# A change to a kernel

A Trainium2 kernel in Tile. Each change is traced through the code before it is run; then its result is given, and at the end why.

## The inputs

From the reference program:

~~~python
D_MODEL = 1024
BATCH = 1
SEQ = 256
DEPTH = 1
HEAD_DIM = 64
SB_HEADS = 8
DIL_GROUPS = ((128, 1), (512, 4), (2048, 16))
DIL_HEADS_PER_GROUP = 4
N_DIL_GROUPS = len(DIL_GROUPS)
DIL_HEADS = DIL_HEADS_PER_GROUP * N_DIL_GROUPS
SB_WIDTH = SB_HEADS * HEAD_DIM
DIL_WIDTH = DIL_HEADS * HEAD_DIM
DIL_OUT_WIDTH = DIL_HEADS_PER_GROUP * HEAD_DIM
IN_COLS = 3 * SB_WIDTH + 3 * DIL_WIDTH + 2 * D_MODEL
Q_BLOCK = 128
ROPE_THETA = 10000.0
PEER_HEADS = 8
PEER_NKEYS = 128
PEER_EXPERTS = PEER_NKEYS * PEER_NKEYS
PEER_QDIM = 256
PEER_HALF = PEER_QDIM // 2
PEER_TOPK = 16
PEER_TOKEN_CHUNK = 128
N_MOD = 6
EPS = 1e-6
PLE_DIM = 256
SGU_CHUNK = 128
SGU_GROUPS = 8
SGU_WIDTH = D_MODEL
SGU_GROUP_DIM = SGU_WIDTH // SGU_GROUPS
ATT_HEADS = 16
ATT_WIDTH = ATT_HEADS * HEAD_DIM
MOBA_BLOCK = 256
MOBA_TOPK = 3
Q_CHUNK = 64
REL_BUCKETS = 32
REL_MAX_DIST = 1024
D_FF = 4 * D_MODEL
SPLITS = (SGU_WIDTH, SGU_WIDTH, ATT_WIDTH, ATT_WIDTH, ATT_WIDTH, D_MODEL, D_MODEL)
def setup_inputs(seed=0):
    out = dict(first_inputs(seed))
    for name, value in second_inputs(seed + 1).items():
        if name != "x":
            out[name + "_2"] = value
    return out
def setup_inputs(seed=0):
    import zlib
    import numpy as np
    out = dict(_drawn_inputs(seed))
    spreads = {}
    factors = {'b_ada': 5.446,
     'g_mix': 8.0,
     'g_ffn': 6.124,
     'ln_v_g_2': 4.943,
     'ln_v_b_2': 8.0,
     'norm_ple_g_2': 26.278}
    for name, (base, spread) in spreads.items():
        noise = np.random.default_rng([zlib.crc32(name.encode()), seed]).standard_normal(out[name].shape)
        drawn = base * np.exp(spread * noise) if base else spread * noise
        out[name] = __import__('jax').numpy.asarray(drawn.astype(out[name].dtype))
    for name, factor in factors.items():
        out[name] = (out[name] * factor).astype(out[name].dtype)
    return out
~~~

## The kernel

This version passes the check below. Parts that the changes do not touch are left out, as marked.

~~~python
import math
from contextlib import ExitStack
import numpy as np
import concourse.bass as bass
import concourse.tile as tile
from concourse import mybir
from concourse._compat import with_exitstack
F32 = mybir.dt.float32
F32R = mybir.dt.float32r
F16 = mybir.dt.float16
U32 = mybir.dt.uint32
AF = mybir.ActivationFunctionType
OP = mybir.AluOpType
# ... lines 14 to 16 left out
P = 128
T = 256
D = 1024
KD = D // P
EPS = 1e-6
NEG = -1e30
SET_EXP, SET_LN, SET_GELU = 0, 6, 11
VEC = {n: i for i, n in enumerate(
# ... lines 25 to 34 left out
GROUP = 32
TB = 16
WSCALE = 2.0 ** 14
class Stream:
    def __init__(self, nc, raw, hl, items):
        self.nc, self.raw, self.hl, self.items = nc, raw, hl, items
        self.tiles = {}
# ... lines 42 to 44 left out
        self.lo_pool = 0.0
# ... lines 46 to 50 left out
            t = self.raw.tile([P, 2048], F32, name="wraw")
# ... lines 52 to 54 left out
    def process(self):
        nc = self.nc
        kind, _, fn = self.items[self.nproc]
        t = self.tiles.pop(self.nproc)
        if kind == "w":
# ... lines 60 to 62 left out
            self.lo_acc += self.lo_pool
# ... lines 64 to 73 left out
    def next(self, name):
# ... lines 75 to 77 left out
        assert got == name, (got, name)
        self.taken += 1
        return hi, lo
    def ahead(self, n):
        while len(self.ready) < self.taken + n and self.nproc < len(self.items):
            self.process()
    def until(self, pred):
        while not pred():
            self.process()
@with_exitstack
def block_kernel(ctx: ExitStack, tc: tile.TileContext, A, out, tap=lambda *a: None):
    nc = tc.nc
    ctx.enter_context(tc.manual_schedule())
    const = ctx.enter_context(tc.tile_pool(name="const", bufs=1))
    raw = ctx.enter_context(tc.tile_pool(name="raw", bufs=RAW_BUFS))
    hlp = ctx.enter_context(tc.tile_pool(name="hl", bufs=HL_BUFS))
    psA = ctx.enter_context(tc.tile_pool(name="psA", bufs=2, space=PSUM))
    dram = ctx.enter_context(tc.tile_pool(name="dram", bufs=1, space=DRAM))
    table = [None]
    def act_set(i):
        if table[0] != i:
            nc.scalar.add_instruction(mybir.InstLoadActFuncSet(
                name=nc.get_next_instruction_name(), ins=[], outs=[], act_func_set_id=i))
            table[0] = i
# ... lines 102 to 117 left out
    act_set(SET_EXP)
    nc.scalar.activation(scol, col("c", 0, KD), AF.Tanh, scale=0.5)
    nc.vector.scalar_tensor_tensor(scol, scol, 1.0, col("c", 0, KD), op0=OP.add, op1=OP.mult)
    nc.vector.tensor_scalar(scol, scol, 0.5, None, op0=OP.mult)
    SH1, SC1, GT1, SH2, SC2, GT2 = (i * KD for i in range(6))
    ada_done = [0] * 6
    hpool = ctx.enter_context(tc.tile_pool(name="hpool", bufs=1))
    adap = ExitStack()
    adps = adap.enter_context(tc.tile_pool(name="adps", bufs=1, space=PSUM))
    ap_pool = adap.enter_context(tc.tile_pool(name="adap", bufs=1))
    acc = ap_pool.tile([P, D], F32, name="adacc")
    acc0 = [acc, ap_pool.tile([P, D], F32, name="adacc2")]
    def ada_step(part, kk):
        def fn(t):
            acc = acc0[part % 2]
            for k in (2 * kk, 2 * kk + 1):
                w = t[:, (k % 2) * D:(k % 2 + 1) * D]
                if k == 0:
                    nc.vector.tensor_scalar(acc, w, scol[:, 0:1], None, op0=OP.mult)
                else:
                    nc.vector.scalar_tensor_tensor(acc, w, scol[:, k:k + 1], acc, op0=OP.mult, op1=OP.add)
# ... lines 139 to 144 left out
    def total(part, acc):
        ps = []
        def fn():
# ... lines 148 to 160 left out
            if part == 1:
                nc.vector.tensor_scalar(gsc[:, 0:KD], m, 1.0, None, op0=OP.add)
            if part == 2:
                nc.vector.tensor_scalar(m, m, 0.5, None, op0=OP.mult)
            if part == 4:
                nc.vector.scalar_tensor_tensor(gsc[:, KD:], m, 1.0, col("g_ffn", 0, KD), op0=OP.add, op1=OP.mult)
# ... lines 167 to 170 left out
    def add(name, n):
# ... lines 172 to 175 left out
    add("w_in", 19)
    add("sbo", 2)
    for i in range(19, 23):
        add_at("w_in", i)
    add("dilo", 1)
    add("w_out", 4)
    add("pq", 8)
# ... lines 183 to 189 left out
    add("w_in2", 28)
    add("w_out2", 4)
# ... lines 192 to 196 left out
    add("ple", 1)
    add("gate", 4)
    items = ada[:8]
    rest = ada[8:]
    for i, m in enumerate(mains):
        items.append(m)
        if rest and (i < 4 or i > 11):
            items.append(rest.pop(0))
    ws = Stream(nc, raw, hlp, items)
    spread = dram.tile([16, P, 384], F32, name="spread")
    def rel_table(rp):
        if True:
            rb = rp.tile([32, 16], F32, name="rb")
            nc.gpsimd.dma_start(rb, A["rel"])
            oh = rp.tile([32, 2, 384], F32, name="ohr")
            nc.gpsimd.dma_start(oh, A["ohrel"])
            ps = psA.tile([P, 2, T], F32, name="mm")
            pv = ps.rearrange("p a b -> p (a b)")
            nc.tensor.matmul(pv[:16, 0:384], rb, oh[:, 0, :], start=True, stop=True)
            v = rp.tile([16, 384], F32, name="relv")
            nc.vector.tensor_add(v, pv[:16, 0:384], oh[:16, 1, :])
            relrow = dram.tile([16, 384], F32, name="relrow")
            nc.gpsimd.dma_start(relrow, v)
            return [lambda i=i: nc.gpsimd.dma_start(
                spread[4 * i:4 * i + 4], bass.AP(tensor=relrow.tensor, offset=relrow.offset + 4 * i * 384,
                                                 ap=[[384, 4], [0, P], [1, 384]])) for i in range(4)]
    def mm3(ps, pairs):
        n = len(pairs)
        for i, (lh, ll, rh, rl) in enumerate(pairs):
            nc.tensor.matmul(ps, lh, rh, start=i == 0, stop=False)
            nc.tensor.matmul(ps, lh, rl, start=False, stop=False)
            nc.tensor.matmul(ps, ll, rh, start=False, stop=i == n - 1)
    def mm3k(ps, pairs_of):
        for k in range(KD):
            for j in range(2):
                (lh, ll, rh, rl) = pairs_of(j, k)
# ... lines 233 to 239 stand in the diff
        res = []
        for j in range(0, nt, 2):
            ps = psA.tile([P, 2, T], F32, name="mm")
            if by_k:
                mm3k(ps, lambda jj, k: (hv[:, k, jj * P:(jj + 1) * P], lv[:, k, jj * P:(jj + 1) * P],
# ... lines 245 to 256 stand in the diff
        ps = psA.tile([P, 2, T], F32, name="mm")
        if by_k:
            mm3k(ps, lambda tt, k: (h[0][:, k, tt * P:(tt + 1) * P], h[1][:, k, tt * P:(tt + 1) * P],
# ... lines 260 to 265 stand in the diff
    def accumulate(acc, hi, lo, ah, al, first, last):
        hv, lv = (x.rearrange("p (i d) -> p i d", i=2) for x in (hi, lo))
        for d, i in ([(d, i) for d in range(8) for i in range(2)] if last else
                     [(d, i) for i in range(2) for d in range(8)]):
            ps = acc[d // 2][:, d % 2, :]
            c = slice(d * P, (d + 1) * P)
            nc.tensor.matmul(ps, hv[:, i, c], ah[:, i, :], start=first and i == 0 and d % 2 == 0, stop=False,
                             skip_group_check=True)
            nc.tensor.matmul(ps, hv[:, i, c], al[:, i, :], start=False, stop=False, skip_group_check=True)
            nc.tensor.matmul(ps, lv[:, i, c], ah[:, i, :], start=False, stop=last and i == 1, skip_group_check=True)
    def split(pool, src, shape, tag, bufs=None):
        kw = {} if bufs is None else {"bufs": bufs}
        hi = pool.tile(shape, F32R, name=tag + "h", **kw)
        lo = pool.tile(shape, F32R, name=tag + "l", **kw)
        nc.scalar.copy(hi, src)
        nc.vector.tensor_sub(lo, src, hi)
        return hi, lo
    def open_pool(name, bufs, **kw):
        return tc.tile_pool(name=name, bufs=bufs, reuse_waits="tile", **kw)
    def squares(pool, src, scale=None):
        sq = pool.tile([P, 2, T], F32, name="sq")
        if scale is None:
            nc.scalar.activation(sq, src, AF.Square)
        else:
            for j in range(2):
                nc.scalar.activation(sq[:, j, :], src[:, j, :], AF.Square, scale=scale[:, j:j + 1])
        return sq
    def ssum2(ps, a, b, first, last):
        for j in range(2):
            nc.tensor.matmul(ps[:, 0, :], ones, a[:, j, :], start=first and j == 0, stop=last and j == 1,
                             skip_group_check=True)
            nc.tensor.matmul(ps[:, 1, :], ones, b[:, j, :], start=False, stop=last and j == 1, skip_group_check=True)
    def ssum(ps, sq, first, last):
        for j in range(2):
            nc.tensor.matmul(ps, ones, sq[:, j, :], start=first and j == 0, stop=last and j == 1)
    rv = const.tile([P, 2, T], F32, name="rv")
    rA, rB = rv[:, 0, :], rv[:, 1, :]
    def rsqrt(pool, v, r):
        act_set(SET_LN)
        y = pool.tile([P, T], F32, name="ny")
        nc.scalar.activation(y, v, AF.Ln)
        nc.scalar.activation(y, y, AF.Exp, scale=-0.5)
        t = pool.tile([P, T], F32, name="nt")
        nc.vector.tensor_mul(t, y, y)
        nc.vector.tensor_mul(t, t, v)
        nc.vector.tensor_scalar(t, t, -0.5, 1.5, op0=OP.mult, op1=OP.add)
        nc.vector.tensor_mul(r, y, t)
    def rstd(pool, ps, r):
        v = pool.tile([P, T], F32, name="nv")
        nc.vector.tensor_scalar(v, ps, 1.0 / D, EPS, op0=OP.mult, op1=OP.add)
        rsqrt(pool, v, r)
    def new_h():
        return hpool.tile([P, KD, T], F32R, name="hh"), hpool.tile([P, KD, T], F32R, name="hlo")
    def scaled(h, k, src, g):
        nc.scalar.activation(h[0][:, k, :], src[:, k, :], AF.Identity, scale=g[:, k:k + 1])
        nc.vector.scalar_tensor_tensor(h[1][:, k, :], src[:, k, :], g[:, k:k + 1], h[0][:, k, :],
                                       op0=OP.mult, op1=OP.subtract)
    def block1():
        es = ExitStack()
        with open_pool("np", 1) as np_, open_pool("psN", 1, space=PSUM) as psN, \
                open_pool("npq", 2) as nq:
            ps = psN.tile([P, T], F32, name="ssq")
            for j in range(0, KD, 2):
                ssum(ps, squares(nq, xT[:, j:j + 2, :]), j == 0, j == KD - 2)
            rstd(np_, ps, rA)
            xn = np_.tile([P, KD, T], F32, name="xn")
            for k in range(KD):
                nc.vector.scalar_tensor_tensor(xn[:, k, :], xT[:, k, :], col("g_mix", k), rA, op0=OP.mult, op1=OP.mult)
            while ws.nproc < 8:
                ws.process()
            while later:
                for f in list(later):
                    f()
            ws.lo_pool = 1.0
            ws.ahead(1)
            ws.lo_pool = 0.0
            h = new_h()
            for k in range(KD + 1):
                if k < KD:
                    nc.vector.tensor_scalar(xn[:, k, :], xn[:, k, :], gsc[:, k:k + 1], modc[:, SH1 + k:SH1 + k + 1],
                                            op0=OP.mult, op1=OP.add)
# ... lines 347 to 349 left out
        b1 = es.enter_context(open_pool("b1", 1))
        ac = es.enter_context(open_pool("b1c", 2))
# ... lines 352 to 366 left out
        def rope(dst, ps):
            t = ac.tile([P, 2, 2, T], F32, name="dsT")
# ... lines 369 to 374 left out
        pz = pes.enter_context(tc.tile_pool(name="pz", bufs=2, space=PSUM))
        pf = pes.enter_context(tc.tile_pool(name="pf", bufs=1, space=PSUM))
# ... lines 377 to 381 left out
        def sb_z(i):
# ... lines 383 to 386 left out
            lL = ac.tile([P, 2, 384], F32, name="ds")
# ... lines 388 to 391 left out
            nc.vector.scalar_tensor_tensor(L, z, 0.0, l, op0=OP.max, op1=OP.add)
# ... lines 393 to 405 left out
        def sb_o(i):
            _, l = st.pop(i)
# ... lines 408 to 425 left out
        def dl_z(i, pd):
# ... lines 427 to 434 left out
            s = ac.tile([P, 3, T], F32, name="ds")
            sv = s[:, :, 0:n]
            nc.vector.scalar_tensor_tensor(sv, z[:, 0:3, 0:n], 0.125, dmask[:, t, :, 0:n], op0=OP.mult, op1=OP.add)
            m = ac.tile([P, 4], F32, name="dm")
            nc.vector.tensor_reduce(m[:, 0:1], sv, axis=AX.XY, op=OP.max)
            nc.vector.tensor_scalar(m[:, 1:2], m[:, 0:1], -1.0, None, op0=OP.mult)
            nc.scalar.activation(sv, sv, AF.Exp, bias=m[:, 1:2], accum_out=m[:, 2:3])
            nc.vector.reciprocal(m[:, 3:4], m[:, 2:3])
            nc.vector.tensor_scalar(sv, sv, m[:, 3:4], None, op0=OP.mult)
            dst[i] = s
        def dl_t(i, pd):
# ... lines 446 to 449 left out
            for g in range(3):
                for kt in range(t + 1):
                    nc.tensor.transpose(pt[:, j, :], s[:, g, kt * P:(kt + 1) * P], ident)
                    j += 1
            sT = ac.tile([P, 6, P], F32, name="dsT")
            nc.scalar.copy(sT[:, 0:j, :], pt[:, 0:j, :])
            dst[i] = sT
        def dl_o(i, pd):
            hh, t = divmod(i, 2)
            sT = dst.pop(i)
# ... lines 460 to 464 left out
            for g in range(3):
                for kt in range(t + 1):
                    c = (4 * g + hh) * 64
                    nc.tensor.matmul(o[r, t * P:(t + 1) * P], vd[:, kt, c:c + 64], sT[:, j, :],
# ... lines 469 to 480 left out
        for u in range(2):
            ps = unit_T("w_in", h, by_k=u == 0)
            nc.scalar.activation(qs[:, 2 * u:2 * u + 2, :], ps, AF.Copy, scale=0.125)
        for u in range(2):
            ps = unit_T("w_in", h)
            nc.scalar.copy(ks[:, 2 * u:2 * u + 2, :], ps)
        s = 0
        for u in range(2):
            ps = unit_tok("w_in", h)
# ... lines 490 to 492 left out
        for dst_t in (qd, kd):
            for g in range(3):
                ps = unit_T("w_in", h)
# ... lines 496 to 498 left out
        for u in range(3):
            ps = unit_tok("w_in", h)
# ... lines 501 to 504 left out
        act_set(SET_EXP)
        with tc.tile_pool(name="pd", bufs=1, space=PSUM) as pd:
            s = 0
            def gates(dst_t, also=()):
                nonlocal s
                for u in range(4):
                    ps = unit_T("w_in", h)
# ... lines 512 to 515 left out
                        also[u]()
            def gated(ps, j, gt, dst_t):
                nc.vector.scalar_tensor_tensor(dst_t[:, j:j + 2, :], gt[:, j:j + 2, :], 1.0, ps, op0=OP.add, op1=OP.mult)
            gates(sgs)
            for u in range(2):
                for x, ps in enumerate(unit_T("sbo", osb, kt=4, nt=4)):
                    gated(ps, 4 * u + 2 * x, sgs, sgs)
                dl_step(s, pd)
                s += 1
            spreads = rel_table(b1)
            gates(sgd, spreads)
            while s < 10:
                dl_step(s, pd)
                s += 1
        mg = [hpool.tile([P, KD, T], F32R, name=n) for n in ("hh", "hlo")]
        hi, lo = ws.next("dilo")
        hv, lv = (x.rearrange("p (k n) -> p k n", k=2) for x in (hi, lo))
        for j in range(0, KD, 2):
            ps = psA.tile([P, 2, T], F32, name="mm")
            for jj in range(2):
                c = slice((j + jj) * P, (j + jj + 1) * P)
                mm3(ps[:, jj, :], [(hv[:, k, c], lv[:, k, c], odl[0][:, k, :], odl[1][:, k, :]) for k in range(2)])
            gated(ps, j, sgd, sgd)
            nc.vector.tensor_add(sgs[:, j:j + 2, :], sgs[:, j:j + 2, :], sgd[:, j:j + 2, :])
            nc.scalar.copy(mg[0][:, j:j + 2, :], sgs[:, j:j + 2, :])
            nc.vector.tensor_sub(mg[1][:, j:j + 2, :], sgs[:, j:j + 2, :], mg[0][:, j:j + 2, :])
        tap("merged", sgs)
        while later:
            for f in list(later):
                f()
        assert all(n == 4 for n in ada_done)
        es.close()
        es = ExitStack()
        ac = es.enter_context(open_pool("np", 2))
        psN = es.enter_context(open_pool("psN", 1, space=PSUM))
# ... lines 551 to 557 stand in the diff
                nc.vector.scalar_tensor_tensor(xT[:, j, :], ps[:, jj, :], modc[:, GT1 + j:GT1 + j + 1], xT[:, j, :],
                                               op0=OP.mult, op1=OP.add)
            sqs.append(squares(ac, xT[:, v, :]))
            if u:
                ssum(pn, sqs.pop(0), u == 1, False)
        ssum(pn, sqs.pop(0), False, True)
        rstd(ac, pn, rA)
        tap("x1", xT)
        es.close()
    def peer():
        es = ExitStack()
        pp = es.enter_context(open_pool("pp", 1))
        p2 = es.enter_context(open_pool("p2", 2))
        rts = ExitStack()
        rt = rts.enter_context(open_pool("rt", 1, side="right"))
        sub = [rt.tile([P, 16, P], F32, name=f"sub{tt}") for tt in range(2)]
        with open_pool("s1", 1) as s1:
            keys = s1.tile([P, 16, P], F32, name="keys")
            nc.gpsimd.dma_start(keys.rearrange("p a b -> p (a b)"), A["keys"])
            qT = s1.tile([P, 16, T], F32, name="qT")
            h = new_h()
            ys = []
            for k in range(KD + 1):
                if k < KD:
                    y = s1.tile([P, T], F32, name="nyk", bufs=3)
                    nc.vector.scalar_tensor_tensor(y, xT[:, k, :], gsc[:, KD + k:KD + k + 1], rA, op0=OP.mult,
                                                   op1=OP.mult)
                    nc.scalar.activation(h[0][:, k, :], y, AF.Identity, bias=modc[:, SH2 + k:SH2 + k + 1])
                    ys.append(y)
                if k:
                    nc.vector.scalar_tensor_tensor(h[1][:, k - 1, :], ys[k - 1], modc[:, SH2 + k - 1:SH2 + k],
                                                   h[0][:, k - 1, :], op0=OP.add, op1=OP.subtract)
            for u in range(8):
                ps = unit_T("pq", h, by_k=u == 0)
                nc.scalar.copy(qT[:, 2 * u:2 * u + 2, :], ps)
            for tt in range(2):
                for b in range(4):
                    ps = psA.tile([P, 2, T], F32, name="mm")
                    pv = ps.rearrange("p a b -> p (a b)")
                    for j in range(4):
                        i = 4 * b + j
                        nc.tensor.matmul(pv[:, j * P:(j + 1) * P], qT[:, i, tt * P:(tt + 1) * P], keys[:, i, :],
                                         start=True, stop=True)
                    nc.scalar.copy(sub[tt][:, 4 * b:4 * b + 4, :], pv.rearrange("p (a b) -> p a b", b=P))
# ... lines 602 to 617 left out
        def topk(tt, hd):
            for p in range(2):
                tmp = rt.tile([P, T], F32, name="tmp", bufs=2)
                top16(s16[:, hd, p, :], i16[:, hd, p, :], sub[tt][:, 2 * hd + p, :], tmp[:, 0:P])
# ... lines 622 to 628 left out
        def decode(tt):
# ... lines 630 to 637 left out
            ij = ijs[tt] = rt.tile([P, 3, 128], F32, name="ij")
            for x in range(2):
# ... lines 640 to 643 left out
                nc.vector.tensor_reduce(ij[:, x, :].rearrange("p (a b) -> p a b", b=16), eq, axis=AX.X, op=OP.add)
            e = ij[:, 2, :].rearrange("p (a b) -> p a b", b=16)
            nc.vector.tensor_sub(e, best, best[:, :, 0:1].to_broadcast([P, 8, 16]))
        def weigh(tt):
            e = ijs[tt][:, 2, :].rearrange("p (a b) -> p a b", b=16)
            act_set(SET_EXP)
            nc.scalar.activation(e, e, AF.Exp)
            sm = rt.tile([P, 2, 8], F32, name="sm")
            nc.vector.tensor_reduce(sm[:, 0, :], e, axis=AX.X, op=OP.add)
            nc.vector.reciprocal(sm[:, 1, :], sm[:, 0, :])
            nc.vector.tensor_scalar(sm[:, 1, :], sm[:, 1, :], WSCALE, None, op0=OP.mult)
            nc.vector.tensor_mul(e, e, sm[:, 1, :, None].to_broadcast([P, 8, 16]))
        def turn(tt):
            ij = ijs.pop(tt)
# ... lines 658 to 660 left out
            c = slice(tt * P, (tt + 1) * P)
# ... lines 662 to 665 left out
        pv_ = es.enter_context(open_pool("pv", 1, space=PSUM))
        pgs = ExitStack()
        pg = pgs.enter_context(open_pool("pg", 2, space=PSUM))
        ras = ExitStack()
        ra = ras.enter_context(open_pool("ra", 1))
        rings = [ra.tile([P, RING_A, T], F32, name="ringA")]
        def ring(i, n):
            got, o = [], 0
            while o < n:
# ... lines 675 to 681 left out
        def do_u(n):
            ps = unit_T("u", h)
            (dst, _, _), = ring(2 * n, 2)
            act_set(SET_GELU)
# ... lines 686 to 695 left out
            nc.vector.tensor_mul(o1, oi, w1[:, None, c].to_broadcast(gs))
            nc.vector.tensor_mul(oi, oi, w2[:, None, c].to_broadcast(gs))
            return oj, o1, oi
        gates = [(g, b) for g in range(4) for b in range(T // TB)]
        hot, gps = {}, []
        def gate_apply():
            if gps:
                g, b, gp = gps.pop(0)
                gi = gp.rearrange("p (t i) -> p i t", t=TB)
                for a, o, m in ring(g * GROUP, GROUP):
                    a = a[:, :, b * TB:(b + 1) * TB]
                    nc.vector.scalar_tensor_tensor(a, gi[:, o:o + m, :], 1.0 / WSCALE, a, op0=OP.mult, op1=OP.mult)
        def gate_step():
            gate_apply()
            g, b = gates.pop(0)
            if gates:
                hot[gates[0]] = hots(*gates[0])
            oj, o1, oi = hot.pop((g, b))
            gp = pg.tile([P, 512], F32, name="g")
            for t in range(TB):
                gv = gp[:, t * GROUP:(t + 1) * GROUP]
                nc.tensor.matmul(gv, oj[:, :, t], o1[:, :, t], start=True, stop=False)
                nc.tensor.matmul(gv, oj[:, :, t], oi[:, :, t], start=False, stop=True)
            gps.append((g, b, gp))
        acc2 = [pv_.tile([P, 2, T], F32, name=f"va{j}") for j in range(4)]
        av = {}
        def v_ahead(n):
            (src, _, _), = ring(2 * n, 2)
            av[n] = split(p2, src, [P, 2, T], "av")
        def do_v(n):
            hi, lo = ws.next("v")
            ah, al = av.pop(n)
            accumulate(acc2, hi, lo, ah, al, n == 0, n == nu - 1)
        nb = T // TB
        gu = GROUP // 2
# ... lines 731 to 741 stand in the diff
                    decode(n // 8)
            if n in (9, 17):
                weigh(n // 16)
            if n in (10, 18):
                turn(n // 16)
            if n == 18:
                rts.close()
                rb = ras.enter_context(open_pool("rb", 1, side="right"))
# ... lines 750 to 756 stand in the diff
            g, i = divmod(n, gu)
            if i == gu - 1:
                gate_apply()
# ... lines 760 to 777 stand in the diff
            nc.vector.scalar_tensor_tensor(xT[:, j, :], acc2[j // 2][:, j % 2, :], modc[:, GT2 + j:GT2 + j + 1],
                                           xT[:, j, :], op0=OP.mult, op1=OP.add)
            scaled(h, j, xT, gfm)
# ... lines 781 to 802 stand in the diff
        es = ExitStack()
        bm = es.enter_context(open_pool("bm", 1))
        vv = bm.tile([P, 2, D], F32, name="vv")
        ps0 = unit_tok("w_in2", h, by_k=True)
        ws.ahead(HL_BUFS)
        factors()
        ps1 = unit_tok("w_in2", h)
        e2 = ExitStack()
        b2 = e2.enter_context(open_pool("b2", 1))
        ac = e2.enter_context(open_pool("b2c", 2))
        rows = bm.tile([P, 2 * D], F32, name="rows")
        nc.gpsimd.dma_start(rows, bass.AP(tensor=A["rows"].tensor, offset=A["rows"].offset, ap=[[0, P], [1, 2 * D]]))
        bsp = b2.tile([P, 8, P], F32, name="bsp")
        nc.gpsimd.dma_start(bsp.rearrange("p a b -> p (a b)"),
                            bass.AP(tensor=A["bsp"].tensor, offset=A["bsp"].offset, ap=[[0, P], [1, D]]))
        wsp = b2.tile([P, 8, P], F32, name="wsp")
        nc.gpsimd.dma_start(wsp, A["wsp"])
        bias = b2.tile([P, 16, T], F32, name="bias")
        nc.gpsimd.dma_start(bias, bass.AP(tensor=spread.tensor, offset=spread.offset + 127,
                                          ap=[[383, P], [P * 384, 16], [1, T]]))
        nc.gpsimd.tensor_mul(wsp, wsp, cst[:, None, C_TRIL:C_TRIL + P].to_broadcast([P, 8, P]))
        ya = b2.tile([P, KD, T], F32, name="ya")
        qT = b2.tile([P, KD, T], F32, name="qT")
        kT = b2.tile([P, KD, T], F32, name="kT")
        va = b2.tile([P, 2, D], F32, name="va")
        yb = b2.tile([P, KD, T], F32, name="yb")
        scl = b2.tile([P, 2], F32, name="scl")
        rB2 = rB[:, None, :].to_broadcast([P, 2, T])
        for u in range(4):
            ps = (ps0, ps1)[u] if u < 2 else unit_tok("w_in2", h)
            if u == 0:
                act_set(SET_GELU)
                for tt in range(2):
                    dg = ac.tile([P, P], F32, name="dg")
                    nc.vector.scalar_tensor_tensor(dg, rB[:, tt * P:(tt + 1) * P], 1.0, ident, op0=OP.mult,
                                                   op1=OP.mult, accum_out=scl[:, tt:tt + 1])
            for tt in range(2):
                nc.scalar.activation(vv[:, tt, u * T:(u + 1) * T], ps[:, tt, :], AF.Gelu_apprx_tanh,
                                     scale=scl[:, tt:tt + 1])
        for u in range(4):
            ps = unit_T("w_in2", h)
# ... lines 844 to 846 left out
            for k in (2 * u, 2 * u + 1):
                nc.vector.scalar_tensor_tensor(xT[:, k, :], xT[:, k, :], col("g_final", k), rA, op0=OP.mult, op1=OP.mult)
        tap("xb", xT)
        def layer_norm(tt):
            x = vv[:, tt, :]
            stt = ac.tile([P, 2, 6], F32, name="bst")
            for i in range(2):
                nc.vector.bn_stats(stt[:, i, :], x[:, i * 512:(i + 1) * 512])
            mv = ac.tile([P, 8], F32, name="bmv")
            nc.vector.bn_aggr(mv[:, 0:2], stt)
            nc.vector.tensor_scalar(mv[:, 2:3], mv[:, 1:2], EPS, None, op0=OP.add)
# ... lines 858 to 861 left out
            nc.vector.tensor_scalar(mv[:, 4:5], mv[:, 4:5], -0.5, 1.5, op0=OP.mult, op1=OP.add)
            nc.vector.tensor_mul(mv[:, 3:4], mv[:, 3:4], mv[:, 4:5])
            nc.vector.tensor_scalar(x, x, mv[:, 0:1], mv[:, 3:4], op0=OP.subtract, op1=OP.mult)
            nc.vector.tensor_mul(x, x, rows[:, 0:D])
            nc.vector.tensor_add(x, x, rows[:, D:2 * D])
        pes = ExitStack()
        pz = pes.enter_context(tc.tile_pool(name="pz2", bufs=2, space=PSUM))
        pf = pes.enter_context(tc.tile_pool(name="pf2", bufs=1, space=PSUM))
        def mix(g):
# ... lines 871 to 873 left out
            t = ac.tile([P, 2, P], F32, name="mxs")
# ... lines 875 to 878 left out
        def at_z(i):
            r = slice(64 * (i % 2), 64 * (i % 2) + 64)
            z = pz.tile([P, 384], F32, name="z2")
            nc.tensor.matmul(z[:, 0:P], qT[r, i // 2, 0:P], kT[r, i // 2, 0:P], start=True, stop=True)
            nc.tensor.matmul(z[:, P:384], qT[r, i // 2, P:T], kT[r, i // 2, :], start=True, stop=True)
            s = ac.tile([P, 384], F32, name="as")
            nc.vector.tensor_add(s[:, 0:P], z[:, 0:P], bias[:, i, P:T])
            nc.vector.tensor_add(s[:, P:384], z[:, P:384], bias[:, i, :])
            m = ac.tile([P, 8], F32, name="am")
            nc.vector.tensor_reduce(m[:, 0:1], s[:, 0:P], axis=AX.X, op=OP.max)
            nc.vector.tensor_reduce(m[:, 1:2], s[:, P:384], axis=AX.X, op=OP.max)
            nc.vector.tensor_scalar(m[:, 2:4], m[:, 0:2], -1.0, None, op0=OP.mult)
            nc.scalar.activation(s[:, 0:P], s[:, 0:P], AF.Exp, bias=m[:, 2:3], accum_out=m[:, 4:5])
            nc.scalar.activation(s[:, P:384], s[:, P:384], AF.Exp, bias=m[:, 3:4], accum_out=m[:, 5:6])
            nc.vector.reciprocal(m[:, 6:8], m[:, 4:6])
            nc.scalar.activation(s[:, 0:P], s[:, 0:P], AF.Identity, scale=m[:, 6:7])
            nc.scalar.activation(s[:, P:384], s[:, P:384], AF.Identity, scale=m[:, 7:8])
            st[i] = s
        def at_t(i):
            s = st[i]
            pt = pf.tile([P, 384], F32, name="apt")
            for j in range(3):
                nc.tensor.transpose(pt[:, j * P:(j + 1) * P], s[:, j * P:(j + 1) * P], ident)
            sT = ac.tile([P, 384], F32, name="asT")
            nc.scalar.copy(sT, pt)
            st[i] = sT
        def at_o(i):
            sT = st.pop(i)
            r = slice(64 * (i % 2), 64 * (i % 2) + 64)
            if i % 2 == 0:
                st["o"] = pf.tile([P, T], F32, name="ao")
            o = st["o"]
            c = slice(64 * i, 64 * i + 64)
            nc.tensor.matmul(o[r, 0:P], va[:, 0, c], sT[:, 0:P], start=True, stop=True)
            nc.tensor.matmul(o[r, P:T], va[:, 0, c], sT[:, P:2 * P], start=True, stop=False)
# ... lines 914 to 932 stand in the diff
                act_set(SET_LN)
                layer_norm(0)
# ... lines 935 to 952 stand in the diff
            if 0 < b < 3:
                mix(3 * b - 1)
        def gate(ps, name):
            t = ac.tile([P, 2, T], F32, name=name)
            nc.vector.tensor_mul(t, ps, rB2)
# ... lines 958 to 971 stand in the diff
            nc.vector.tensor_add(t, t, ya[:, v, :])
            nc.scalar.copy(mg[0][:, v, :], t)
            nc.vector.tensor_sub(mg[1][:, v, :], t, mg[0][:, v, :])
        assert step[0] == 18
        tap("yb", yb)
        e2.close()
        pes.close()
        tail(mg)
        es.close()
# ... lines 981 to 987 stand in the diff
        ph = split(b3, pf_in, [P, 2, T], "ph")
        pn = psN.tile([P, T], F32, name="ssq")
# ... lines 990 to 996 stand in the diff
                scaled(h, k, xT, col("norm_ffn", 0, KD))
            sqs.append(squares(ac, xT[:, v, :]))
            if u:
                ssum(pn, sqs.pop(0), u == 1, False)
        tap("x3", xT)
        with tc.tile_pool(name="pff", bufs=1, space=PSUM) as pff:
            acc2 = [pff.tile([P, 2, T], F32, name=f"fa{j}") for j in range(4)]
            hid = {}
            def ff1(n):
                ps = unit_T("ff1", h, by_k=n == 0)
                r = ac.tile([P, 2, T], F32, name="fr")
                nc.scalar.activation(r, ps, AF.Relu)
                fh = ac.tile([P, 2, T], F32R, name="fh")
                fl = ac.tile([P, 2, T], F32R, name="fl")
                nc.vector.tensor_mul(r, r, r)
                nc.scalar.copy(fh, r)
                nc.vector.tensor_sub(fl, r, fh)
                hid[n] = (fh, fl)
            def ff2(n):
                fh, fl = hid.pop(n)
                hi, lo = ws.next("ff2")
                accumulate(acc2, hi, lo, fh, fl, n == 0, n == 15)
            ff1(0)
            ssum(pn, sqs.pop(0), False, True)
            rstd(ac, pn, rA)
            nc.vector.tensor_mul(rA, rA, rA)
            for n in range(16):
                if n + 1 < 16:
                    ff1(n + 1)
                ff2(n)
            h = new_h()
            rA2 = rA[:, None, :].to_broadcast([P, 2, T])
            pn = psN.tile([P, T], F32, name="ssq")
            for j in range(0, KD, 2):
                v = slice(j, j + 2)
                t = ac.tile([P, 2, T], F32, name="fr")
                nc.vector.tensor_mul(t, acc2[j // 2], rA2)
                nc.vector.tensor_add(xT[:, v, :], xT[:, v, :], t)
# ... lines 1035 to 1042 stand in the diff
        hv, lv = (x.rearrange("p (k n) -> p k n", k=2) for x in (hi, lo))
        for j in range(0, KD, 2):
            ps = psA.tile([P, 2, T], F32, name="mm")
            for jj in range(2):
# ... lines 1047 to 1065 stand in the diff
            if u:
                ssum(pn2, sqs.pop(0), u == 1, False)
        ssum(pn2, sqs.pop(0), False, True)
        rstd(ac, pn2, rA)
        g = col("norm_final", 0, KD)
        ov = out
        o = b3.tile([P, KD, T], F32, name="o")
        for k in range(KD):
            nc.vector.scalar_tensor_tensor(o[:, k, :], xT[:, k, :], g[:, k:k + 1], rA, op0=OP.mult, op1=OP.mult)
            if k % 2:
                nc.sync.dma_start(ov[:, k - 1:k + 1, :], o[:, k - 1:k + 1, :])
        es.close()
    block1()
    adap.close()
    block2(*peer())
def _cols(w):
    k, n = w.shape
    return np.ascontiguousarray(w.reshape(k // P, P, n // 256, 256).transpose(2, 1, 0, 3)).reshape(n // 256, P, -1)
def _wide(w, kt, n):
    r, c = w.shape
    a = w.reshape(r // (kt * P), kt, P, c // n, n).transpose(0, 3, 2, 1, 4)
    return np.ascontiguousarray(a).reshape(-1, P, kt * n)
def _vec8(v):
    return np.ascontiguousarray(np.asarray(v).reshape(-1, P).T)
def _consts():
    i = np.arange(P)
    c = np.zeros((P, NCONST), np.float32)
    c[:, C_ID:C_ID + P] = np.eye(P)
    c[:, C_NTRI:C_NTRI + P] = np.where(i[:, None] > i[None, :], -1.0, 0.0)
    c[:, C_NONE:C_NONE + P] = -1.0
    c[:, C_SB:C_SB + P] = i[:, None] < i[None, :]
    c[:, C_TRIL:C_TRIL + P] = i[:, None] <= i[None, :]
    c[:, C_IOTA:C_IOTA + P] = i[None, :]
    c1 = np.zeros((P, NCONST1), np.float32)
    half = 32
# ... lines 1101 to 1106 left out
    for tt in range(2):
        t = tt * P + i
        for g, (w, r) in enumerate(((128, 1), (512, 4), (2048, 16))):
            d = t[:, None] - s[None, :]
            m[:, tt, g][(d >= 0) & (d <= w) & (d % r == 0)] = 0.0
# ... lines 1112 to 1122 left out
def _pack(i):
# ... lines 1124 to 1130 left out
    w = f["w_ada"][0].reshape(4, 2, P, 6, D).transpose(3, 0, 2, 1, 4)
    a["w_ada"] = np.ascontiguousarray(w).reshape(24, P, 2 * D)
    w = f["w_in"][0]
    def halves(c0):
        x = w[:, c0:c0 + 768].reshape(D, 3, 4, 2, 32)
        return x.transpose(0, 1, 3, 2, 4).reshape(D, 768)
# ... lines 1137 to 1139 left out
    a["w_out"] = _cols(f["w_out"][0])
# ... lines 1141 to 1150 left out
    a["w_in2"] = _cols(np.concatenate(parts, axis=1))
    a["w_out2"] = _cols(f["w_out_2"][0])
    a["ff1"] = _cols(f["w_ff1_2"][0])
    a["ff2"] = _wide(f["w_ff2_2"][0], 2, 1024)
    a["gate"] = _cols(f["w_ple_gate_2"][0])
# ... lines 1156 to 1162 left out
def kernel(**inputs):
# ... lines 1164 to 1174 left out
    return np.ascontiguousarray(y.transpose(1, 0, 2).reshape(D, T).T).reshape(1, T, D)
~~~

## The check

Each version is built for the chip and then run in the instruction-level simulator with its race detector on. The run must end, and the outputs must be finite and agree with the reference within bounds. A version can fail by a data race, a semaphore race, a deadlock, NaN or inf, wrong values, a read of memory that it has not written, or a refusal by the build. The simulator fills memory that was never written with NaN and refuses most reads of bytes that still belong to an earlier tile. Tile gives a tile its slot at its first write; tiles of one tag take their slots in the order in which the code first writes them, while other ready work may be reordered; a deadlock over slots is found when the kernel is built. The race detector takes semaphore waits and drains, with what follows from them, as order. Queue order serves between TensorE's matmuls and transposes, except in the row-tile case below; on another engine it does not order a compute instruction's write after an earlier compute instruction's read, whatever the distance. It also counts as data races, when nothing orders them, two engines on one PSUM bank and 32-partition quadrant, reads included; two matmuls from different row tiles of one tiling mode into one bank and quadrant; and two Pool instructions in which different Q7 cores both read or both write the same 16 partitions, the cores being counted from each operand's start partition. A wait on an engine's compute instruction covers its earlier compute instructions. Most reads of SBUF or PSUM bytes last written under another tensor's name are refused, padding included.

## Change 1, to the kernel above

~~~diff
--- before.py
+++ after.py
@@ -233,7 +233,7 @@
                 nc.tensor.matmul(ps[:, j, :], lh, rh, start=k == 0 and j == 0, stop=False, skip_group_check=True)
                 nc.tensor.matmul(ps[:, j, :], lh, rl, start=False, stop=False, skip_group_check=True)
                 nc.tensor.matmul(ps[:, j, :], ll, rh, start=False, stop=k == KD - 1, skip_group_check=True)
-    def unit_T(name, h, kt=KD, nt=2, by_k=False):
+    def unit_T(name, h, kt=KD, nt=2, by_k=False, mid=None):
         hi, lo = ws.next(name)
         hv = hi.rearrange("p (k n) -> p k n", k=kt)
         lv = lo.rearrange("p (k n) -> p k n", k=kt)
@@ -245,12 +245,14 @@
                                         h[0][:, k, :], h[1][:, k, :]))
                 return ps
             for jj in range(2):
+                if jj and mid:
+                    mid()
                 c = (j + jj) * P
                 mm3(ps[:, jj, :], [(hv[:, k, c:c + P], lv[:, k, c:c + P], h[0][:, k, :], h[1][:, k, :])
                                    for k in range(kt)])
             res.append(ps)
         return res if len(res) > 1 else res[0]
-    def unit_tok(name, h, by_k=False):
+    def unit_tok(name, h, by_k=False, mid=None):
         hi, lo = ws.next(name)
         hv = hi.rearrange("p (k n) -> p k n", k=KD)
         lv = lo.rearrange("p (k n) -> p k n", k=KD)
@@ -260,6 +262,8 @@
                                     hv[:, k, :], lv[:, k, :]))
             return ps
         for tt in range(2):
+            if tt and mid:
+                mid()
             s = slice(tt * P, (tt + 1) * P)
             mm3(ps[:, tt, :], [(h[0][:, k, s], h[1][:, k, s], hv[:, k, :], lv[:, k, :]) for k in range(KD)])
         return ps
@@ -551,7 +555,7 @@
         pn = psN.tile([P, T], F32, name="ssq")
         sqs = []
         for u in range(4):
-            ps = unit_T("w_out", mg)
+            ps = unit_T("w_out", mg, by_k=u == 0)
             v = slice(2 * u, 2 * u + 2)
             for jj in range(2):
                 j = 2 * u + jj
@@ -731,11 +735,9 @@
         ws.lo_pool = 1.0
         for n in range(2 * gu):
             do_u(n)
-            due = 4 * nb - min(nb, -(-(n - 18) * nb // (2 * gu - 20))) if n >= 19 else 4 * nb
+            due = 4 * nb - min(nb + 1, -(-(n - 18) * (nb + 1) // (2 * gu - 19))) if n >= 19 else 4 * nb
             while len(gates) > due:
                 gate_step()
-            if n == 2 * gu - 1:
-                gate_apply()
             if n < 16:
                 topk(n // 8, n % 8)
                 if n % 8 == 7:
@@ -750,7 +752,7 @@
                 rings.append(rb.tile([P, RING_B, T], F32, name="ringB"))
                 ws.lo_pool = 0.5
                 hot[gates[0]] = hots(*gates[0])
-        assert len(gates) == 3 * nb
+        assert len(gates) == 3 * nb - 1
         v_ahead(0)
         ws.lo_pool = 0.0
         for n in range(nu):
@@ -760,18 +762,22 @@
             if n + 1 < nu:
                 v_ahead(n + 1)
             do_v(n)
-            due = max(0, (3 - g) * nb - min(nb, i + 1 + (i >= 4) + (i >= 9)))
-            while len(gates) > due:
+            if gates:
                 gate_step()
             if n + 2 * gu < nu:
                 do_u(n + 2 * gu)
+            elif n == 2 * gu:
+                ws.lo_pool = 0.3
+            elif n == 3 * gu:
+                ws.lo_pool = 0.0
         pgs.close()
         ras.close()
         h = new_h()
+        act_set(SET_LN)
         end = ExitStack()
         psN = end.enter_context(open_pool("psN", 1, space=PSUM, side="right"))
         np_ = end.enter_context(open_pool("npe", 1, side="right"))
-        nq = end.enter_context(open_pool("npq", 4, side="right"))
+        nq = end.enter_context(open_pool("npq", 8, side="right"))
         pn = psN.tile([P, 2, T], F32, name="ssq")
         sqs = []
         for j in range(KD):
@@ -781,22 +787,17 @@
             if j % 2:
                 v = slice(j - 1, j + 1)
                 sqs.append((squares(nq, xT[:, v, :]), squares(nq, xT[:, v, :], col("g_final", j - 1, 2))))
-            if j in (3, 5):
-                a, b = sqs.pop(0)
-                ssum2(pn, a, b, j == 3, False)
         tap("x2", xT)
         es.close()
         def factors():
-            while sqs:
-                a, b = sqs.pop(0)
-                ssum2(pn, a, b, False, not sqs)
-            rstd(np_, pn[:, 0, :], rA)
-            v = np_.tile([P, T], F32, name="nv")
-            nc.vector.tensor_mul(v, rA, rA)
-            nc.vector.tensor_mul(v, v, pn[:, 1, :])
-            nc.vector.tensor_scalar(v, v, 1.0 / D, EPS, op0=OP.mult, op1=OP.add)
-            rsqrt(np_, v, rB)
-            nc.vector.tensor_mul(rB, rB, rA)
+            for i, (a, b) in enumerate(sqs):
+                ssum2(pn, a, b, i == 0, i == len(sqs) - 1)
+            v = np_.tile([P, 2, T], F32, name="nv2")
+            nc.vector.tensor_scalar(v[:, 0, :], pn[:, 0, :], 1.0 / D, EPS, op0=OP.mult, op1=OP.add)
+            nc.vector.tensor_scalar(v[:, 1, :], v[:, 0, :], EPS, None, op0=OP.mult)
+            nc.vector.scalar_tensor_tensor(v[:, 1, :], pn[:, 1, :], 1.0 / D, v[:, 1, :], op0=OP.mult, op1=OP.add)
+            rsqrt(np_, v[:, 1, :], rB)
+            rsqrt(np_, v[:, 0, :], rA)
             end.close()
         return h, factors
     def block2(h, factors):
@@ -914,19 +915,20 @@
             nc.tensor.matmul(o[r, P:T], va[:, 1, c], sT[:, 2 * P:384], start=False, stop=True)
             if i % 2:
                 nc.scalar.copy(yb[:, i // 2, :], o)
-        def at_step(s):
-            if s < 16:
-                at_z(s)
+        step = [0]
+        def first():
+            if step[0] < 16:
+                at_z(step[0])
+        def fill():
+            s = step[0]
+            step[0] += 1
             if 0 <= s - 1 < 16:
                 at_t(s - 1)
             if 0 <= s - 2 < 16:
                 at_o(s - 2)
-        step = [0]
-        def fill():
-            at_step(step[0])
-            step[0] += 1
         for b in range(4):
-            ps = unit_T("w_in2", h)
+            m = first if b else None
+            ps = unit_T("w_in2", h, mid=m)
             nc.vector.scalar_tensor_tensor(qT[:, 2 * b:2 * b + 2, :], ps, 0.125, rB2, op0=OP.mult, op1=OP.mult)
             if b == 0:
                 ws.lo_pool = 1.0
@@ -935,18 +937,16 @@
             else:
                 ws.lo_pool = 0.0
                 fill()
-            if b:
                 mix(3 * b - 3)
-            ps = unit_T("w_in2", h)
+            ps = unit_T("w_in2", h, mid=m)
             nc.vector.tensor_mul(kT[:, 2 * b:2 * b + 2, :], ps, rB2)
             if b == 0:
                 layer_norm(1)
                 act_set(SET_EXP)
             else:
                 fill()
-            if b:
                 mix(3 * b - 2)
-            ps = unit_tok("w_in2", h)
+            ps = unit_tok("w_in2", h, mid=first)
             for tt in range(2):
                 nc.scalar.activation(va[:, tt, b * T:(b + 1) * T], ps[:, tt, :], AF.Identity, scale=scl[:, tt:tt + 1])
             fill()
@@ -958,14 +958,14 @@
             nc.scalar.activation(t, t, AF.Tanh, scale=0.5)
             return t
         for u in range(4):
-            t = gate(unit_T("w_in2", h), "gt")
+            t = gate(unit_T("w_in2", h, mid=first), "gt")
             yv = ya[:, 2 * u:2 * u + 2, :]
             nc.vector.scalar_tensor_tensor(yv, t, 1.0, yv, op0=OP.add, op1=OP.mult)
             fill()
         tap("ya", ya)
         mg = [bm.tile([P, KD, T], F32R, name=n) for n in ("vv", "rows")]
         for u in range(4):
-            t = gate(unit_T("w_in2", h), "gt")
+            t = gate(unit_T("w_in2", h, mid=first), "gt")
             fill()
             v = slice(2 * u, 2 * u + 2)
             nc.vector.scalar_tensor_tensor(t, t, 1.0, yb[:, v, :], op0=OP.add, op1=OP.mult)
@@ -981,7 +981,7 @@
     def tail(mg):
         es = ExitStack()
         b3 = es.enter_context(open_pool("b3", 1))
-        ac = es.enter_context(open_pool("b3c", 3))
+        ac = es.enter_context(open_pool("b3c", 4))
         psN = es.enter_context(open_pool("psN", 1, space=PSUM))
         pf_in = b3.tile([P, 2, T], F32, name="pin")
         nc.gpsimd.dma_start(pf_in, A["p"])
@@ -990,7 +990,7 @@
         h = new_h()
         sqs = []
         for u in range(4):
-            ps = unit_T("w_out2", mg)
+            ps = unit_T("w_out2", mg, by_k=u == 0)
             v = slice(2 * u, 2 * u + 2)
             nc.vector.scalar_tensor_tensor(xT[:, v, :], ps, 0.5, xT[:, v, :], op0=OP.mult, op1=OP.add)
             for k in (2 * u, 2 * u + 1):
@@ -1035,8 +1035,6 @@
                 for k in (j, j + 1):
                     scaled(h, k, xT, col("norm_ple", 0, KD))
                 sqs.append(squares(ac, xT[:, v, :]))
-                if len(sqs) > 2:
-                    ssum(pn, sqs.pop(0), j == 4, False)
         tap("x4", xT)
         pj = b3.tile([P, KD, T], F32, name="pj")
         hi, lo = ws.next("ple")
@@ -1047,19 +1045,21 @@
                 c = slice((j + jj) * P, (j + jj + 1) * P)
                 mm3(ps[:, jj, :], [(hv[:, k, c], lv[:, k, c], ph[0][:, k, :], ph[1][:, k, :]) for k in range(2)])
             nc.scalar.activation(pj[:, j:j + 2, :], ps, AF.Copy, scale=0.5)
-        while sqs:
-            ssum(pn, sqs[0], False, len(sqs) == 1)
-            sqs.pop(0)
+        for i, sq in enumerate(sqs):
+            ssum(pn, sq, i == 0, i == 3)
+        sqs = []
         rstd(ac, pn, rB)
         rB2 = rB[:, None, :].to_broadcast([P, 2, T])
         act_set(SET_EXP)
         pn2 = psN.tile([P, T], F32, name="ssq2")
         for u in range(4):
-            ps = unit_T("gate", h)
+            ps = unit_T("gate", h, by_k=u == 0)
             v = slice(2 * u, 2 * u + 2)
             t = ac.tile([P, 2, T], F32, name="gt3")
             nc.vector.tensor_mul(t, ps, rB2)
             nc.scalar.activation(t, t, AF.Tanh, scale=0.5)
+            if u == 3:
+                act_set(SET_LN)
             nc.vector.scalar_tensor_tensor(t, t, 1.0, pj[:, v, :], op0=OP.add, op1=OP.mult)
             nc.vector.tensor_add(xT[:, v, :], xT[:, v, :], t)
             sqs.append(squares(ac, xT[:, v, :]))
~~~

### Trace

1. Hunks in order.
 - `unit_T` and `unit_tok` gain `mid`, called between the two halves of one `psA` bank.
 - `w_out`, `w_out2` and `gate` use `by_k` at u == 0.
 - The `peer` first loop gets a new `due`; its closing `gate_apply` goes, and the assert becomes `3 * nb - 1`.
 - The second loop does one `gate_step` per trip, and `lo_pool` changes at two trips.
 - `act_set(SET_LN)` moves earlier; pool `npq` goes from 4 to 8.
 - `factors` does all the `ssum2` calls, with new tile `nv2`, and makes rB before rA.
 - `at_step` is split into `first` (`at_z`) and `fill` (`at_t`, `at_o`).
 - In `tail`, `b3c` goes from 3 to 4, the `pn` sums come after `ple`, and `SET_LN` is loaded at u == 3.

2. `by_k`: does the second half start correctly? `mm3k` has `start=k == 0 and j == 0`, so only the first matmul clears the bank. The Trainium skill's PSUM page states that this clears the bits of the whole 2 KiB bank in the written quadrants, so the first j = 1 matmul overwrites. `mg` is [P, 8, T] with `kt=KD`, so indices k 0..7 are in range. The `return ps` leaves one [P, 2, T] tile, as callers expect.

3. `mid` in the plain path: half 0 finishes its group, `at_z` writes `z2` in pool `pz2`, then half 1 starts with `start=True`. That clears half 0's bits, not its data, and nothing accumulates there any more. `at_z` takes no `psA` tile and calls no `ws.next`, so the held `hi`/`lo` and `ps` are undisturbed.

4. First gate loop, nb = gu = 16. For n = 18, due = 64. For n = 19, ceil(17/13) = 2, due 62: steps (0,0) and (0,1). Step (0,0) takes `hot[gates[0]]`, set at the end of n = 18. For n = 25, ceil(119/13) = 10. For n = 30, ceil(204/13) = 16, due 48. For n = 31, 17, due 47. The assert asks for 48 - 1 = 47, which holds.

5. Is (0,15) applied before `v_ahead(0)` without the removed `gate_apply`? The 17th step at n = 31 begins with `gate_apply()`, which pops (0,15), then issues (1,0), left pending. `v_ahead(0)` reads rows 0 and 1 of group 0, all sixteen blocks of which are done. (1,0) scales rows 32..63, written by `do_u(16)` to `do_u(31)`; its apply comes at n = 0 of the next loop, after all of them.

6. Second loop, taking nu = 64 from four groups of gu. At n = 0 the step applies (1,0) and issues (1,1). At n = 14 it applies (1,14) and issues (1,15). At n = 15 the `i == gu - 1` branch applies (1,15), then `v_ahead(16)` reads rows 32 and 33: complete. The step at 15 then issues (2,0), and `do_u(47)` follows it. Could (2,0) touch a row not yet written? Its apply is at n = 16, and `do_u(47)` supplies the last rows, 94 and 95, at n = 15.

7. Later trips: n = 31 applies (2,15) before `v_ahead(32)`, issues (3,0), then runs `do_u(63)`; (3,0) is applied at n = 32. Of 47 steps the last, at n = 46, issues (3,15). Trip 47 applies it before `v_ahead(48)`, and `if gates` stops further steps. One `g` tile is pending at any time plus the new one, within `pg`'s two. The ring writes of `do_u` keep their trips. `lo_pool` takes effect at n = 32 and 48, where `do_u` no longer runs; the body of `process` is left out, but the values 0.3 and 0.0 lie between ones already used.

8. `npq`: the j loop makes two `sq` tiles at j = 1, 3, 5, 7, eight in all, and none is read before `factors`. Are there eight slots? Yes, `bufs` is 8, so no write waits on a later reader. The extra 8 KiB, plus about 1 KiB for `nv2`, opens after `ras.close()` has freed both rings and closes before `b2` opens. PSUM is unchanged there.

9. `factors` arithmetic. Before: rB = rA / sqrt(rA²·m2 + EPS), with rA = 1/sqrt(m1 + EPS). That equals 1/sqrt(m2 + EPS·(m1 + EPS)). Now v0 = m1 + EPS, v1 = EPS·v0, then v1 = pn1/D + v1: the same number. The `scalar_tensor_tensor` has one PSUM input, `pn[:, 1, :]`, and one in SBUF; the PSUM page's limit is one. `ny` and `nt` (one slot each) serve two `rsqrt` calls, the second after the first's readers. `ssum2` starts only at i == 0, j == 0 on half 0, so half 1 overwrites cleared bits and then adds.

10. Tables: after the early `SET_LN` only Identity, Square and copies are printed before `factors`; `rsqrt` uses Ln and Exp from that set. The Trainium skill's ScalarE page puts cheap functions in every set. GELU is reloaded at u == 0 of the next loop. In `tail`, `SET_LN` follows the last Tanh; Square and then Ln follow it.

11. Attention order. b = 0: only the v unit calls `first`, so `at_z(0)` reads qT and kT chunk 0, written by the q and k units just before, with `SET_EXP` already loaded. Then `fill` sets step 1 and does nothing else. b = 1: `at_z(1)` in the q unit, `at_t(0)`; `at_z(2)` in the k unit reads chunk 1 from b = 0; then `at_t(1)`, `at_o(0)`. b = 3: z7, z8, z9; z9 needs chunk 4, written at b = 2.

12. Does the split break the count or double a head? `first` reads `step[0]` without advancing it and each unit calls it once before its `fill`. Fills: 1 + 9 + 8 = 18, matching the assert. At step 17 `at_o(15)` writes yb chunk 7 before u = 3 reads chunks 6 and 7. Emission order stays z(s), t(s-1), o(s-2), so `as`, `asT` and `z2` hold two each. The z tiles alternate slots by parity, so row tiles 0 and 64 do not share a bank at once. Vector adds on z are queued before the evacuation of half 1, and need the z matmuls but not half 1: no cycle.

13. `tail`, `sq`: four x4 tiles live until after `ple`, with four slots; the earlier four were consumed by the `ssum` right after `ff1(0)`. The sums start at i == 0 and stop at 3. `sqs = []` leaves the gate loop clean. PSUM: `ssq`, `ssq2`, `psA` 2, `pff` 4 make 8 at most.

14. Space in `tail`: b3c has nv, ny, nt (1 KiB each) and sq, fr, fh, fl, gt3 (2 KiB each), 13 KiB × 4 = 52; b3 has 2 + 4 + 8 + 8 = 22; total 74 KiB. The closed b2 held 4 + 4 + 16 + 40 = 64 KiB, and b2c twice about 6.5 KiB, so at least 77 KiB was there. It fits in the room freed.

15. Forecast: no place leads to a failure. The riskiest access is the read of group 0 by `v_ahead(0)` after the removed `gate_apply`, closed by the 17th `gate_step` at n = 31. The likeliest remaining trouble is in omitted lines, such as `hots` or `process`.

Verdict before the run: it passes the check (chance of passing: 88 in 100).

### Result

The version passed the check.

## Why change 1 passed

A near version deadlocked:

~~~text
DeadlockException: Deadlock detected!
Tile wraw_13553 (needed by I-13554, InstDMACopy from kernel.py::52) is waiting for a slot of tag 'wraw' (without tag= or offset=, a tile's tag is its name) of pool 'raw' (bufs=4); all of that tag's slots are held by wraw_13262, wraw_13320, wraw_13378, wraw_13432.
Tile sq_13526 (needed by I-13527, InstActivation from kernel.py::292) is waiting for a slot of tag 'sq' (without tag= or offset=, a tile's tag is its name) of pool 'npq' (bufs=4); all of that tag's slots are held by sq_13504, sq_13506, sq_13515, sq_13517.
If the tiles on a line above must be live at the same time, raise bufs= for their tag or give some of them another tag.
[cut]
~~~

From that version to this one:

~~~diff
--- before.py
+++ after.py
@@ -778,5 +778,5 @@
         psN = end.enter_context(open_pool("psN", 1, space=PSUM, side="right"))
         np_ = end.enter_context(open_pool("npe", 1, side="right"))
-        nq = end.enter_context(open_pool("npq", 4, side="right"))
+        nq = end.enter_context(open_pool("npq", 8, side="right"))
         pn = psN.tile([P, 2, T], F32, name="ssq")
         sqs = []
~~~

The change removed the early sums (`if j in (3, 5):` with `ssum2(pn, a, b, j == 3, False)`). So the loop over j now makes two `sq` tiles at j = 1, 3, 5 and 7, eight in all, and their only readers are the `ssum2` calls in `factors`. `factors` is called after `ps0 = unit_tok("w_in2", h, by_k=True)` and `ws.ahead(HL_BUFS)`. `open_pool("npq", 8, side="right")` gives each of the eight its own slot.

The near version kept 4. Its message names four `sq` tiles holding every slot of `npq` and a further `sq`, needed by an InstActivation, waiting. That is the fifth, at j = 5, whose slot needs a `ssum2` coded after `unit_tok`.

The second line shows `wraw` stuck with all four slots held. The likely tie, since the message does not name the pair: the blocked Square holds up later work on the scalar queue, so `scaled` for the remaining k and the weight splitting do not run. Then `unit_tok` and, behind it on TensorE, the sums cannot run either. The old code freed a pair at j = 3 and at j = 5, so four slots served. The deciding rule, a tile waits until a slot of its tag is released, comes from the message and the code.

On a chip. No chip run of this version is shown, and a pass in the simulator leaves that open.

The trace in hindsight. The forecast was right. Step 8 decided it: eight `sq` tiles, none read before `factors`, eight slots; the near run shows that four are too few.

Step 11 can be recounted at "b = 3: z7, z8, z9; z9 needs chunk 4, written at b = 2". One `first` at b = 0 and three per later b give z7 to z9 at b = 3, but z9 uses `qT[r, i // 2, ...]`, chunk 4, and `2 * b:2 * b + 2` at b = 2 writes chunks 4 and 5, so that holds; the step has no false number.

Steps 6 and 7 assumed nu = 64, and step 7 rested on the left-out body of `process`; step 14's room came from partial sums. The pass settles those doubts for the simulator.

To carry over. When a change defers the readers of a rotating tile past its loop, count every tile of that tag live until the first deferred reader, and check that `bufs` covers them, since a full tag can block the queue that the reader's inputs need.
